# A change to a kernel

A Trainium2 kernel in Tile. Each change is traced through the code before it is run; then its result is given, and at the end why.

## The reference

~~~python
import numpy as np
def setup_inputs():
    batch = 8
    seq_len = 2048
    n_heads = 8
    d_head = 64
    return {
        "x": np.random.randn(batch, seq_len, n_heads, d_head).astype(np.float32),
        "cos": np.random.randn(seq_len, d_head // 2).astype(np.float32),
        "sin": np.random.randn(seq_len, d_head // 2).astype(np.float32),
    }
def reference(x: np.ndarray, cos: np.ndarray, sin: np.ndarray) -> np.ndarray:
    x1 = x[..., : x.shape[-1] // 2]
    x2 = x[..., x.shape[-1] // 2 :]
    cos = cos[None, :, None, :]
    sin = sin[None, :, None, :]
    out1 = x1 * cos - x2 * sin
    out2 = x1 * sin + x2 * cos
    return np.concatenate([out1, out2], axis=-1)
import numpy as _np_drawn
_drawn = setup_inputs
def setup_inputs():
    _np_drawn.random.seed(90595198)
    return _drawn()
~~~

## The kernel

This version passes the check below.

~~~python
import dataclasses
from contextlib import ExitStack
import concourse.bass as bass
import concourse.tile as tile
from concourse import bass_utils, mybir
from concourse._compat import with_exitstack
@with_exitstack
def kernel_body(
    ctx: ExitStack,
    tc: tile.TileContext,
    x: bass.AP,
    cos: bass.AP,
    sin: bass.AP,
    out: bass.AP,
):
    nc = tc.nc
    keep = tc.keep_in_program_order
    f32 = mybir.dt.float32
    PSUM = bass.MemoryType.PSUM
    B, S, H, D = x.shape
    Dh = D // 2
    P = 128
    HD = H * D
    R = S // P
    ROW = R * HD
    UNIT = 4 * HD
    NBUF = 5
    C = 512
    last = B - 1
    xv = x.rearrange("b (q r) h d -> b q (r h d)", q=P)
    ov = out.rearrange("b (q r) h d -> b q (r h d)", q=P)
    cos_src = cos.rearrange("(q r) d -> q r d", q=P)
    sin_src = sin.rearrange("(q r) d -> q r d", q=P)
    pool = ctx.enter_context(tc.tile_pool(name="sb", bufs=1))
    psum = ctx.enter_context(tc.tile_pool(name="ps", bufs=1, space=PSUM))
    def sb(name, shape):
        return pool.tile([P] + shape, f32, tag=name, name=name)
    cos_sb = sb("cos_sb", [R, Dh])
    sin_sb = sb("sin_sb", [R, Dh])
    sgn = sb("sgn", [R, 2, Dh])
    eye = sb("eye", [P])
    neye = sb("neye", [P])
    xts = [sb(f"xt{i}", [ROW]) for i in range(NBUF)]
    t2 = sb("t2", [4 * UNIT])
    t1 = psum.tile([P, UNIT], f32, tag="t1", name="t1")
    cos_ps = psum.tile([P, R, Dh], f32, tag="cp", name="cos_ps")
    sin_ps = psum.tile([P, R, Dh], f32, tag="sp", name="sin_ps")
    o = psum.tile([P, 2 * C], f32, tag="o", name="o")
    class Count:
        def __init__(self, name):
            self.sem = nc.alloc_semaphore(name)
            self.n = 0
        def by(self, ins, n=1):
            ins.then_inc(self.sem, n)
            self.n += n
            return self, self.n
    def wait(engine, point):
        engine.wait_ge(point[0].sem, point[1])
    crit = tc.tile_critical(no_gpsimd_drain=True)
    crit.__enter__()
    dve, prod, mm, act = (Count(n) for n in ("dve", "prod", "mm", "act"))
    pair = [Count(f"pair{i}") for i in range(4)]
    landed = {}
    stored = {}
    read = [None] * 4
    known = {"gpsimd": set(), "vector": set()}
    def load(b):
        parts = [(0, 4), (4, 4), (8, 8)] if b == 0 else [(0, R)]
        if b >= NBUF:
            for point in stored[b - NBUF]:
                wait(nc.sync, point)
        for lo, n in parts:
            cols = slice(lo * HD, (lo + n) * HD)
            ins = nc.sync.dma_start(out=xts[b % NBUF][:, cols], in_=xv[b, :, cols])
            point = Count(f"ld{b}_{lo}").by(ins, 16)
            for r in range(lo, lo + n):
                landed[(b, r)] = point
            if b == 0 and lo == 0:
                cos_in = Count("cos_in").by(nc.sync.dma_start(out=cos_sb, in_=cos_src), 16)
        return cos_in if b == 0 else None
    def store(b, lo, n, needs):
        engine = nc.sync if b == last else nc.scalar
        for point in needs:
            wait(engine, point)
        cols = slice(lo * HD, (lo + n) * HD)
        ins = engine.dma_start(out=ov[b, :, cols], in_=xts[b % NBUF][:, cols])
        stored.setdefault(b, []).append(Count(f"st{b}_{lo}").by(ins, 16))
    sin_in = Count("sin_in").by(nc.scalar.dma_start(out=sin_sb, in_=sin_src), 16)
    cos_in = load(0)
    for b in range(1, NBUF):
        load(b)
    wait(nc.gpsimd, prod.by(nc.gpsimd.memset(eye, 0.0)))
    eye_done = prod.by(
        nc.gpsimd.affine_select(
            out=eye,
            in_=eye,
            compare_op=mybir.AluOpType.not_equal,
            fill=1.0,
            base=0,
            pattern=[[-1, P]],
            channel_multiplier=1,
        )
    )
    wait(nc.scalar, sin_in)
    nsin_done = act.by(nc.scalar.mul(sgn[:, :, 0, :], sin_sb, -1.0))
    wait(nc.scalar, cos_in)
    cos_done = act.by(nc.scalar.copy(cos_ps, cos_sb))
    sgn_done = act.by(nc.scalar.copy(sgn[:, :, 1, :], sin_sb))
    sin_done = act.by(nc.scalar.copy(sin_ps, sin_sb))
    wait(nc.scalar, eye_done)
    neye_done = act.by(nc.scalar.mul(neye, eye, -1.0))
    def repeat(table, n):
        dims = [table.ap[0][:], table.ap[1][:], [0, n]] + [d[:] for d in table.ap[2:]]
        return dataclasses.replace(table, ap=dims)
    def region(b, lo, n):
        return xts[b % NBUF][:, lo * HD : (lo + n) * HD]
    def products(buf, n):
        return t2[:, buf * UNIT : buf * UNIT + n * HD]
    def sines(b, lo, n, buf, count):
        xt = region(b, lo, n)
        if read[buf]:
            wait(nc.gpsimd, read[buf])
        if landed[(b, lo)] not in known["gpsimd"]:
            known["gpsimd"].add(landed[(b, lo)])
            wait(nc.gpsimd, landed[(b, lo)])
        if (b, lo) == (0, 0):
            xu = xt.rearrange("p (g u d) -> p g u d", u=2, d=Dh)
            tu = products(buf, n).rearrange("p (g u d) -> p g u d", u=2, d=Dh)
            for u, tab in ((1, sin_sb), (0, sgn[:, :, 0, :])):
                wait(nc.gpsimd, sin_in if u else nsin_done)
                done = count.by(
                    nc.gpsimd.tensor_mul(
                        out=tu[:, :, u, :].rearrange("p (r h) d -> p r h d", h=H),
                        in0=xu[:, :, 1 - u, :].rearrange("p (r h) d -> p r h d", h=H),
                        in1=repeat(tab[:, lo : lo + n, :], H),
                    )
                )
            wait(nc.gpsimd, sgn_done)
            return done
        x5 = xt.rearrange("p (r h u d) -> p r h u d", r=n, h=H, u=2)
        swapped = dataclasses.replace(
            x5, offset=x5.offset + Dh, ap=[d[:] for d in x5.ap[:3]] + [[-Dh, 2], x5.ap[4][:]]
        )
        return count.by(
            nc.gpsimd.tensor_mul(
                out=products(buf, n).rearrange("p (r h u d) -> p r h u d", r=n, h=H, u=2),
                in0=swapped,
                in1=repeat(sgn[:, lo : lo + n], H),
            )
        )
    def times(out, table, b, lo, n):
        return nc.vector.tensor_mul(
            out=out.rearrange("p (r k d) -> p r k d", r=n, d=Dh),
            in0=region(b, lo, n).rearrange("p (r k d) -> p r k d", r=n, d=Dh),
            in1=repeat(table[:, lo : lo + n, :], 2 * H),
        )
    t1_read = cos_done
    self_known = 0
    copied = neye_done
    def vector_waits(*points):
        nonlocal self_known
        for point in points:
            if point in known["vector"] or (point[0] is dve and point[1] <= self_known):
                continue
            if point[0] is dve:
                self_known = point[1]
            wait(nc.vector, point)
    def on_vector(b, lo, n, buf):
        nonlocal t1_read
        sines(b, lo, n, buf, pair[buf])
        vector_waits(landed[(b, lo)], t1_read)
        known["vector"].add(landed[(b, lo)])
        wait(nc.vector, pair[buf].by(times(t1[:, : n * HD], cos_ps, b, lo, n)))
        t1_read = read[buf] = dve.by(
            nc.vector.tensor_add(out=region(b, lo, n), in0=t1[:, : n * HD], in1=products(buf, n))
        )
        return t1_read
    def on_tensor(b, lo, n, buf, crossed=False):
        nonlocal copied
        if crossed:
            vector_waits(landed[(b, lo)], *read[buf : buf + n // 4], sin_done)
            made = dve.by(times(products(buf, n), sin_ps, b, lo, n))
            vector_waits(made)
        else:
            made = sines(b, lo, n, buf, prod)
            wait(nc.vector, made)
        known["vector"].add(landed[(b, lo)])
        wait(nc.tensor, dve.by(times(region(b, lo, n), cos_ps, b, lo, n)))
        for j in range(0, n, 2):
            wait(nc.tensor, copied)
            cs = slice(j * HD, (j + 2) * HD)
            xj, tj = region(b, lo, n)[:, cs], products(buf, n)[:, cs]
            pattern = "p (u g d) -> p u g d" if crossed else "p (g u d) -> p g u d"
            if crossed:
                xu = xj.rearrange("p (g u d) -> p u g d", u=2, d=Dh)
                tu = tj.rearrange("p (g u d) -> p u g d", u=2, d=Dh)
            for k in range(2):
                oc = o[:, k * C : (k + 1) * C]
                xk = xu[:, k] if crossed else xj[:, k * C : (k + 1) * C]
                tk = tu[:, 1 - k] if crossed else tj[:, k * C : (k + 1) * C]
                nc.tensor.matmul(oc, eye, xk, start=True, stop=False)
                sign = neye if crossed and k == 0 else eye
                ins = nc.tensor.matmul(oc, sign, tk, start=False, stop=True)
            summed = mm.by(ins)
            wait(nc.scalar, summed)
            out = xu if crossed else xj
            src = o.rearrange("p (u g d) -> p u g d", u=2, d=Dh) if crossed else o
            copied = act.by(nc.scalar.copy(out, src))
            read[buf + j // 4] = summed
        return copied
    wait(nc.tensor, eye_done)
    for b in range(B):
        if b == 0:
            plan = [("A", 0, 4, 0), ("B", 4, 4, 2), ("B", 8, 4, 3), ("A", 12, 4, 1)]
            shares = [(0, 4), (4, 4), (12, 4), (8, 4)]
        elif b == last:
            plan = [("B", 0, 4, 2), ("A", 4, 4, 0), ("A", 8, 4, 1), ("A", 12, 4, 0)]
            shares = [(0, 8), (8, 4), (12, 4)]
        elif b % 2:
            plan = [("C", 0, 8, 0), ("A", 8, 4, 2), ("A", 12, 4, 3)]
            shares = [(0, R)]
        else:
            plan = [("B", 0, 4, 2), ("A", 4, 4, 0), ("B", 8, 4, 3), ("A", 12, 4, 1)]
            shares = [(0, R)]
        done = {}
        for kind, lo, n, buf in plan:
            point = on_vector(b, lo, n, buf) if kind == "A" else on_tensor(b, lo, n, buf, kind == "C")
            for r in range(lo, lo + n):
                done[r] = point
            while shares and all(r in done for r in range(shares[0][0], sum(shares[0]))):
                s0, sn = shares.pop(0)
                needs = {}
                for r in range(s0, s0 + sn):
                    count, v = done[r]
                    needs[count] = max(v, needs.get(count, 0))
                store(b, s0, sn, needs.items())
        if b + NBUF <= last:
            load(b + NBUF)
    for b in range(last + 1 - NBUF, B):
        for point in stored[b]:
            wait(nc.sync, point)
    crit.__exit__(None, None, None)
_INS = ['x', 'cos', 'sin']
_OUTS = [((8, 2048, 8, 64), 'float32')]
def kernel(**inputs):
    import numpy as _np
    import concourse.bacc as _bacc
    import concourse.tile as _tile
    from concourse import mybir as _mybir
    from concourse.bass_utils import run_bass_kernel_spmd as _run
    nc = _bacc.Bacc("TRN2", target_bir_lowering=False, num_devices=1)
    arrays, args = {}, []
    for name in _INS:
        a = _np.ascontiguousarray(inputs[name])
        if a.dtype.kind in "iu":
            a = a.astype(_np.int64)
        arrays[f"in_{name}_dram"] = a
        args.append(nc.dram_tensor(f"in_{name}_dram", a.shape, _mybir.dt.from_np(a.dtype), kind="ExternalInput").ap())
    for i, (shape, dtype) in enumerate(_OUTS):
        dt = _mybir.dt.from_np(_np.dtype(dtype))
        args.append(nc.dram_tensor(f"out_{i}_dram", shape, dt, kind="ExternalOutput").ap())
    with _tile.TileContext(nc) as tc:
        kernel_body(tc, *args)
    r = _run(nc, [arrays], core_ids=[0])
    got = tuple(r.results[0][f"out_{i}_dram"] for i in range(len(_OUTS)))
    return got[0]
~~~

## The check

Each version is built for the chip and then run in the instruction-level simulator with its race detector on. The run must end, and the outputs must be finite and agree with the reference within bounds. A version can fail by a data race, a semaphore race, a deadlock, NaN or inf, wrong values, a read of memory that it has not written, or a refusal by the build. The simulator fills memory that was never written with NaN and refuses most reads of bytes that still belong to an earlier tile. Tile gives a tile its slot at its first write; tiles of one tag take their slots in the order in which the code first writes them, while other ready work may be reordered; a deadlock over slots is found when the kernel is built.

## Change 1, to the kernel above

~~~diff
--- before.py
+++ after.py
@@ -41,11 +41,12 @@
     eye = sb("eye", [P])
     neye = sb("neye", [P])
     xts = [sb(f"xt{i}", [ROW]) for i in range(NBUF)]
-    t2 = sb("t2", [4 * UNIT])
-    t1 = psum.tile([P, UNIT], f32, tag="t1", name="t1")
+    RING = 18
+    t2 = sb("t2", [RING * HD])
+    t1 = psum.tile([P, 5 * HD], f32, tag="t1", name="t1")
     cos_ps = psum.tile([P, R, Dh], f32, tag="cp", name="cos_ps")
     sin_ps = psum.tile([P, R, Dh], f32, tag="sp", name="sin_ps")
-    o = psum.tile([P, 2 * C], f32, tag="o", name="o")
+    o = psum.tile([P, HD], f32, tag="o", name="o")
     class Count:
         def __init__(self, name):
             self.sem = nc.alloc_semaphore(name)
@@ -59,13 +60,28 @@
     crit = tc.tile_critical(no_gpsimd_drain=True)
     crit.__enter__()
     dve, prod, mm, act = (Count(n) for n in ("dve", "prod", "mm", "act"))
-    pair = [Count(f"pair{i}") for i in range(4)]
+    pairs = [Count(f"pair{i}") for i in range(5)]
     landed = {}
     stored = {}
-    read = [None] * 4
-    known = {"gpsimd": set(), "vector": set()}
+    read = [None] * RING
+    known = {}
+    def need(engine, *points):
+        for count, v in points:
+            if v > known.get((engine, count), 0):
+                known[(engine, count)] = v
+                engine.wait_ge(count.sem, v)
+    head = 0
+    def place(n):
+        nonlocal head
+        if head + n > RING:
+            head = 0
+        at, head = head, head + n
+        before = {}
+        for p in filter(None, read[at : at + n]):
+            before[p[0]] = max(p[1], before.get(p[0], 0))
+        return at, list(before.items())
     def load(b):
-        parts = [(0, 4), (4, 4), (8, 8)] if b == 0 else [(0, R)]
+        parts = [(0, 5), (5, 5), (10, 6)] if b == 0 else [(0, R)]
         if b >= NBUF:
             for point in stored[b - NBUF]:
                 wait(nc.sync, point)
@@ -89,7 +105,7 @@
     cos_in = load(0)
     for b in range(1, NBUF):
         load(b)
-    wait(nc.gpsimd, prod.by(nc.gpsimd.memset(eye, 0.0)))
+    need(nc.gpsimd, prod.by(nc.gpsimd.memset(eye, 0.0)))
     eye_done = prod.by(
         nc.gpsimd.affine_select(
             out=eye,
@@ -104,6 +120,8 @@
     wait(nc.scalar, sin_in)
     nsin_done = act.by(nc.scalar.mul(sgn[:, :, 0, :], sin_sb, -1.0))
     wait(nc.scalar, cos_in)
+    wait(nc.scalar, landed[(0, 0)])
+    known[(nc.vector, landed[(0, 0)][0])] = 16
     cos_done = act.by(nc.scalar.copy(cos_ps, cos_sb))
     sgn_done = act.by(nc.scalar.copy(sgn[:, :, 1, :], sin_sb))
     sin_done = act.by(nc.scalar.copy(sin_ps, sin_sb))
@@ -114,20 +132,17 @@
         return dataclasses.replace(table, ap=dims)
     def region(b, lo, n):
         return xts[b % NBUF][:, lo * HD : (lo + n) * HD]
-    def products(buf, n):
-        return t2[:, buf * UNIT : buf * UNIT + n * HD]
-    def sines(b, lo, n, buf, count):
+    def products(at, n):
+        return t2[:, at * HD : (at + n) * HD]
+    def sines(b, lo, n, count):
+        at, before = place(n)
         xt = region(b, lo, n)
-        if read[buf]:
-            wait(nc.gpsimd, read[buf])
-        if landed[(b, lo)] not in known["gpsimd"]:
-            known["gpsimd"].add(landed[(b, lo)])
-            wait(nc.gpsimd, landed[(b, lo)])
+        need(nc.gpsimd, *before, landed[(b, lo)])
         if (b, lo) == (0, 0):
             xu = xt.rearrange("p (g u d) -> p g u d", u=2, d=Dh)
-            tu = products(buf, n).rearrange("p (g u d) -> p g u d", u=2, d=Dh)
+            tu = products(at, n).rearrange("p (g u d) -> p g u d", u=2, d=Dh)
             for u, tab in ((1, sin_sb), (0, sgn[:, :, 0, :])):
-                wait(nc.gpsimd, sin_in if u else nsin_done)
+                need(nc.gpsimd, sin_in if u else nsin_done)
                 done = count.by(
                     nc.gpsimd.tensor_mul(
                         out=tu[:, :, u, :].rearrange("p (r h) d -> p r h d", h=H),
@@ -135,19 +150,15 @@
                         in1=repeat(tab[:, lo : lo + n, :], H),
                     )
                 )
-            wait(nc.gpsimd, sgn_done)
-            return done
+            need(nc.gpsimd, sgn_done)
+            return at, done
         x5 = xt.rearrange("p (r h u d) -> p r h u d", r=n, h=H, u=2)
         swapped = dataclasses.replace(
             x5, offset=x5.offset + Dh, ap=[d[:] for d in x5.ap[:3]] + [[-Dh, 2], x5.ap[4][:]]
         )
-        return count.by(
-            nc.gpsimd.tensor_mul(
-                out=products(buf, n).rearrange("p (r h u d) -> p r h u d", r=n, h=H, u=2),
-                in0=swapped,
-                in1=repeat(sgn[:, lo : lo + n], H),
-            )
-        )
+        out = products(at, n).rearrange("p (r h u d) -> p r h u d", r=n, h=H, u=2)
+        ins = nc.gpsimd.tensor_mul(out=out, in0=swapped, in1=repeat(sgn[:, lo : lo + n], H))
+        return at, count.by(ins)
     def times(out, table, b, lo, n):
         return nc.vector.tensor_mul(
             out=out.rearrange("p (r k d) -> p r k d", r=n, d=Dh),
@@ -155,76 +166,66 @@
             in1=repeat(table[:, lo : lo + n, :], 2 * H),
         )
     t1_read = cos_done
-    self_known = 0
     copied = neye_done
-    def vector_waits(*points):
-        nonlocal self_known
-        for point in points:
-            if point in known["vector"] or (point[0] is dve and point[1] <= self_known):
-                continue
-            if point[0] is dve:
-                self_known = point[1]
-            wait(nc.vector, point)
-    def on_vector(b, lo, n, buf):
-        nonlocal t1_read
-        sines(b, lo, n, buf, pair[buf])
-        vector_waits(landed[(b, lo)], t1_read)
-        known["vector"].add(landed[(b, lo)])
-        wait(nc.vector, pair[buf].by(times(t1[:, : n * HD], cos_ps, b, lo, n)))
-        t1_read = read[buf] = dve.by(
-            nc.vector.tensor_add(out=region(b, lo, n), in0=t1[:, : n * HD], in1=products(buf, n))
-        )
+    turn = 0
+    def on_vector(b, lo, n):
+        nonlocal t1_read, turn
+        pair = pairs[turn]
+        turn = (turn + 1) % len(pairs)
+        at, _ = sines(b, lo, n, pair)
+        need(nc.vector, landed[(b, lo)], t1_read)
+        wait(nc.vector, pair.by(times(t1[:, : n * HD], cos_ps, b, lo, n)))
+        t1_read = dve.by(
+            nc.vector.tensor_add(out=region(b, lo, n), in0=t1[:, : n * HD], in1=products(at, n))
+        )
+        read[at : at + n] = [t1_read] * n
         return t1_read
-    def on_tensor(b, lo, n, buf, crossed=False):
+    def on_tensor(b, lo, n, crossed=False):
         nonlocal copied
         if crossed:
-            vector_waits(landed[(b, lo)], *read[buf : buf + n // 4], sin_done)
-            made = dve.by(times(products(buf, n), sin_ps, b, lo, n))
-            vector_waits(made)
+            at, before = place(n)
+            need(nc.vector, landed[(b, lo)], *before, sin_done)
+            need(nc.vector, dve.by(times(products(at, n), sin_ps, b, lo, n)))
         else:
-            made = sines(b, lo, n, buf, prod)
-            wait(nc.vector, made)
-        known["vector"].add(landed[(b, lo)])
+            at, made = sines(b, lo, n, prod)
+            need(nc.vector, made)
+            known[(nc.vector, landed[(b, lo)][0])] = 16
         wait(nc.tensor, dve.by(times(region(b, lo, n), cos_ps, b, lo, n)))
-        for j in range(0, n, 2):
+        xt, prods = region(b, lo, n), products(at, n)
+        if crossed:
+            xu, tu = (a.rearrange("p (g u d) -> p g u d", u=2, d=Dh) for a in (xt, prods))
+            groups = [slice(j * 2 * H, (j + 1) * 2 * H) for j in range(n // 2)]
+            work = [(xu[:, g, u], tu[:, g, 1 - u], eye if u else neye) for g in groups for u in range(2)]
+        else:
+            cols = [slice(j * HD, (j + 1) * HD) for j in range(n)]
+            work = [(xt[:, c], prods[:, c], eye) for c in cols]
+        for xj, tj, sign in work:
             wait(nc.tensor, copied)
-            cs = slice(j * HD, (j + 2) * HD)
-            xj, tj = region(b, lo, n)[:, cs], products(buf, n)[:, cs]
-            pattern = "p (u g d) -> p u g d" if crossed else "p (g u d) -> p g u d"
-            if crossed:
-                xu = xj.rearrange("p (g u d) -> p u g d", u=2, d=Dh)
-                tu = tj.rearrange("p (g u d) -> p u g d", u=2, d=Dh)
-            for k in range(2):
-                oc = o[:, k * C : (k + 1) * C]
-                xk = xu[:, k] if crossed else xj[:, k * C : (k + 1) * C]
-                tk = tu[:, 1 - k] if crossed else tj[:, k * C : (k + 1) * C]
-                nc.tensor.matmul(oc, eye, xk, start=True, stop=False)
-                sign = neye if crossed and k == 0 else eye
-                ins = nc.tensor.matmul(oc, sign, tk, start=False, stop=True)
-            summed = mm.by(ins)
+            nc.tensor.matmul(o, eye, xj, start=True, stop=False)
+            summed = mm.by(nc.tensor.matmul(o, sign, tj, start=False, stop=True))
             wait(nc.scalar, summed)
-            out = xu if crossed else xj
-            src = o.rearrange("p (u g d) -> p u g d", u=2, d=Dh) if crossed else o
-            copied = act.by(nc.scalar.copy(out, src))
-            read[buf + j // 4] = summed
+            src = o.rearrange("p (g d) -> p g d", d=Dh) if crossed else o
+            copied = act.by(nc.scalar.copy(xj, src))
+            read[at : at + n] = [summed] * n
         return copied
     wait(nc.tensor, eye_done)
     for b in range(B):
+        shares = [(0, R)]
         if b == 0:
-            plan = [("A", 0, 4, 0), ("B", 4, 4, 2), ("B", 8, 4, 3), ("A", 12, 4, 1)]
-            shares = [(0, 4), (4, 4), (12, 4), (8, 4)]
+            plan = [("A", 0, 5), ("A", 5, 5), ("B", 10, 1), ("A", 11, 5)]
+            shares = [(0, 5), (5, 5), (10, 6)]
         elif b == last:
-            plan = [("B", 0, 4, 2), ("A", 4, 4, 0), ("A", 8, 4, 1), ("A", 12, 4, 0)]
-            shares = [(0, 8), (8, 4), (12, 4)]
-        elif b % 2:
-            plan = [("C", 0, 8, 0), ("A", 8, 4, 2), ("A", 12, 4, 3)]
-            shares = [(0, R)]
+            plan = [("A", 0, 5), ("A", 5, 5), ("A", 10, 4), ("A", 14, 2)]
+            shares = [(0, 10), (10, 4), (14, 2)]
+        elif b in (1, 3):
+            plan = [("C", 0, 6), ("A", 6, 5), ("A", 11, 5)]
+        elif b in (2, 4):
+            plan = [("B", 0, 6), ("A", 6, 5), ("A", 11, 5)]
         else:
-            plan = [("B", 0, 4, 2), ("A", 4, 4, 0), ("B", 8, 4, 3), ("A", 12, 4, 1)]
-            shares = [(0, R)]
+            plan = [("B", 0, 1), ("A", 1, 5), ("A", 6, 5), ("A", 11, 5)]
         done = {}
-        for kind, lo, n, buf in plan:
-            point = on_vector(b, lo, n, buf) if kind == "A" else on_tensor(b, lo, n, buf, kind == "C")
+        for kind, lo, n in plan:
+            point = on_vector(b, lo, n) if kind == "A" else on_tensor(b, lo, n, kind == "C")
             for r in range(lo, lo + n):
                 done[r] = point
             while shares and all(r in done for r in range(shares[0][0], sum(shares[0]))):
@@ -238,7 +239,7 @@
             load(b + NBUF)
     for b in range(last + 1 - NBUF, B):
         for point in stored[b]:
-            wait(nc.sync, point)
+            wait(nc.gpsimd, point)
     crit.__exit__(None, None, None)
 _INS = ['x', 'cos', 'sin']
 _OUTS = [((8, 2048, 8, 64), 'float32')]
~~~

### Trace

1. Hunks in order.
- Buffers: `t2` becomes 18 slots of HD=512 floats, `t1` grows from 4 to 5 banks, `o` shrinks from 2 banks to 1.
- Sync state: five `pairs`, `read` per slot, `known` keyed by (engine, Count), new `need`, new `place`; batch 0 loads in parts (0,5), (5,5), (10,6).
- The memset wait goes through `need`.
- Scalar also waits for `landed[(0, 0)]`, and vector is marked as knowing it.
- `products`/`sines` take a slot; `on_vector` rotates pairs; `on_tensor` does one bank per step.
- New plans and shares; the final store waits move from sync to gpsimd.

2. SBUF space. `xts` 5×32768 = 163840; `t2` 18×512×4 = 36864; `cos_sb` and `sin_sb` 2048 each; `sgn` 4096; `eye` and `neye` 512 each. The total is 209920 bytes. The Trainium skill's SBUF page gives about 208 KiB usable (224 − 16), so about 2,900 remain. PSUM: `t1` 10240 bytes is 5 banks, `cos_ps`, `sin_ps` and `o` one each: 8 of 8. It fits exactly, with `o` in one bank as a 512-column matmul needs.

3. First trip. The point `landed[(0, 0)]` exists before scalar waits on it, since `load(0)` ran earlier. Act counts: nsin 1, cos 2, sgn 3, sin 4, neye 5. Does vector read x(0,0..4) unordered, its own landed wait being skipped? Its `need(nc.vector, landed[(b, lo)], t1_read)` waits act≥2; that increment belongs to `cos_done`, issued behind `wait(nc.scalar, landed[(0, 0)])`. The order holds through scalar. GpSimd waits for landed itself, then sin_in, then nsin (act≥1), so both halves of slots 0–4 are written before pair0 reaches 2; vector's multiply makes 3, and the add waits for 3.

4. Ring and pairs by hand, with A-chunks numbered. Can gpsimd increment a reused pair before vector's earlier wait on it has passed?
- b0: A1 slots 0–4 pair0; A2 5–9 pair1; B slot 10; A3 11–15 pair2; head 16.
- b1: C wraps to 0–5, vector waiting dve of A2. A4 6–10 pair3 waits A2 and B's mm. A5 11–15 pair4 waits A3.
- b2: B 0–5 waits C's mm. A6 6–10 pair0 waits A4 (previous pair0 user A1). A7 11–15 pair1 waits A5 (previous A2).
- b3: C 0–5 waits B's mm; A8 pair2 waits A6 (previous A3); A9 pair3 waits A7 (previous A4).
- b4: B; A10 pair4 waits A8 (previous A5); A11 pair0 waits A9 (previous A6).

5. Continued.
- b5: B fits at slot 16, never used before. A12 wraps to 0–4, pair1, waits b4's mm; previous user A7, and gpsimd already waited A9. A13 5–9 pair2 waits b4's mm and A10 (previous A8). A14 10–14 pair3 waits A11 (previous A9).
- b6: B slot 15 waits A11. A15 0–4 pair4 waits A12 (previous A10). A16 5–9 pair0 waits A13 (previous A11). A17 10–14 pair1 waits A14 (previous A12).
- b7: A18 0–4 pair2 waits A15 (previous A13); A19 pair3 waits A16 (previous A14); A20 10–13 pair4 waits A17 (previous A15); A21 14–15 pair0 waits A17 and b6's mm (previous A16).

Every reuse follows a dve point at or past the add that followed the earlier wait, so no foreign increment meets a pair wait. `dve` is incremented by vector alone, so its points are ordered.

6. Slot reuse in the data sense. `read[at : at + n] = [summed] * n` is overwritten each step and ends at the last matmul's count. TensorE matmuls complete in program order, as the Trainium skill's TensorE page states, so that count covers every earlier read. For A, the add is the only reader, and it follows the gpsimd write through the pair. No slot is overwritten early. `place` takes the maximum per Count, so mixed slots wait for both.

7. `need` skipping. An entry is raised only where a wait is emitted, or by the explicit marks. In B the mark `known[(nc.vector, landed...)] = 16` follows `need(nc.vector, made)`, and `made` came from gpsimd behind its own landed wait. For b0, B(10,1) marks the Count that A(11,5) then uses, which is the same part. Batches from 5 on have fresh Counts, so no stale mark applies.

8. `t1` and vector. `times` into `t1` waits for the previous add through `t1_read`; other intervening dve points only raise the known value. In C the sine product is waited for before the in-place cosine product writes the region, covering the same-engine hazard. The multiply has one PSUM input (a table), the add one (`t1`); tables and `t1` sit in different banks.

9. `on_tensor` arithmetic. For C, n=6 gives 48 heads in three groups of 16; `xu[:, g, u]` is [128,16,32], 512 columns. u=0 uses `tu` half 1 with `neye`: x1·cos − x2·sin. u=1 uses half 0 with `eye`: x2·cos + x1·sin. The copy goes back to the same half. For B each step is one row against signed products. Both agree with the reference. `start=True` covers all of `o` each time.
Is the single `o` bank hit by two engines? `wait(nc.tensor, copied)` precedes each pair of matmuls and `wait(nc.scalar, summed)` each copy, so they alternate. The first `copied` is neye_done, which also covers `neye`.

10. Shapes. With n=1, `x5` is [P,1,8,2,32], and `repeat` inserts its step-0 dimension after dim 1, matching. Offsets of `swapped` stay inside the row range. `t1[:, : n * HD]` reaches 2560 at most, exactly its width.

11. Stores and loads. Plans cover 16 rows in each case: 5+5+1+5, 6+5+5, 1+5+5+5, 5+5+4+2. The shares match; (10,6) in b0 takes act and dve points, each the maximum. Every load into a reused buffer waits all of `stored[b - NBUF]`, and those stores follow all readers.

12. Ending and deadlock. GpSimd now waits for stores of b3–b7; b0–b2 were waited by sync before loads. Each wait names an increment issued earlier in the trace, so no cycle can form. The flag `no_gpsimd_drain` does not remove these waits from gpsimd's queue.

13. Weighing. No fault was found. The riskiest new access is gpsimd's write into a recycled ring slot with a rotated pair, closed by `need(nc.gpsimd, *before, landed[(b, lo)])`. Residual doubt lies in the SBUF margin of about 3 KiB and the exit. The forecast is that the version passes.

Verdict before the run: it passes the check (chance of passing: 88 in 100).

### Result

The version passed the check.

## Why change 1 passed

A near version failed with a semaphore race:

~~~text
SemaphoreRace: DVE (I-423) waits for semaphore $106 pair2 >= 12, which can be met by Pool (I-418) (incremented it to 11), DVE (I-421) (incremented it to 12) and also by Pool (I-418) (incremented it to 11), Pool (I-441) (incremented it to 13): on hardware the wait may pass after either.
~~~

From that version to this one:

~~~diff
--- before.py
+++ after.py
@@ -61,5 +61,5 @@
     crit.__enter__()
     dve, prod, mm, act = (Count(n) for n in ("dve", "prod", "mm", "act"))
-    pairs = [Count(f"pair{i}") for i in range(3)]
+    pairs = [Count(f"pair{i}") for i in range(5)]
     landed = {}
     stored = {}
~~~

The easiest place to break is the reuse of a pair semaphore by Pool while vector still waits on it. The line that keeps it right is `pairs = [Count(f"pair{i}") for i in range(5)]`.

The rule comes from the message: a wait must not be reachable by different increments. With `range(3)`, pair2 serves chunks 3, 6, 9, 12, 15, 18 and 21 of the "A" kind, two increments each. So pair2 >= 12 is chunk 18, `("A", 0, 5)` of the last batch, and the Pool increment to 13 (I-441) is chunk 21, `("A", 14, 2)`.

Chunk 21 takes slots 14 and 15. Their last readers are chunk 17's add and the matmul of batch 6's one-row "B". Pool's `need(nc.gpsimd, *before, landed[(b, lo)])` therefore orders it behind neither chunk 18's wait nor the increment to 12 by chunk 18's multiply, which that wait counts. An increment to 13 can replace one of those that the wait expects.

With five, chunk 21 uses pair0, last used by chunk 16. Chunk 17's add, which Pool has waited for, comes after chunk 16's wait on vector. The other reuses are covered in the same way by slot waits.

The trace in hindsight. The forecast was right. Steps 4 and 5 decided it: they ask whether Pool can increment a reused pair before the earlier wait has passed, and the recount of slots and pairs agrees through chunk 21 on pair0, whose previous user is chunk 16. One clause of step 3 is too strong: vector's first multiply waits for no Pool product, so pair0 can reach 2 while one half of slots 0–4 is still unwritten, and only the add's wait for 3 covers both halves. The SBUF sum recounts to 209920 bytes with about 2,900 left. Step 13 names the recycled slot with a rotated pair and credits the slot waits; the number of pairs matters as much, since the near version has the same waits. Step 12 rests partly on what the closing code of the critical section does. The pass settles its two doubts for the checker, the space margin and the exit; it settles nothing about the chip.

To carry over. When semaphores rotate over chunks and the only back-pressure is buffer-slot reuse, check for each reuse, small last chunks included, that the producer's slot wait lies at or past the consumer's earlier wait on that semaphore, or at or past the increments which that wait counts.
